# Raw-Bass kernel for the whole block: macaron FFNs, dilated attention and conformer conv with split-fp32 matmuls and hand-written semaphores

A Trainium2 kernel in raw Bass, reviewed for correctness before it was run.

## The reference

~~~python
import jax, jax.numpy as jnp
from jax import lax
import numpy as np
D_MODEL = 1024
BATCH = 1
SEQ = 1024
DEPTH = 1
D_MIX = D_MODEL
ATTN_HEADS = 8
HEAD_DIM = 64
D_ATTN = ATTN_HEADS * HEAD_DIM
D_CONV = D_MIX - D_ATTN
CONV_GROUPS = 8
CONV_K = 31
DILATED_PATTERNS = ((128, 1), (512, 4), (2048, 16))
BLK = 128
D_FF = 2816
D_IN = 3 * D_ATTN + 2 * D_CONV
EPS = 1e-6
kernel_name = "hybrid_dilated_attn_conformer_conv_macaron"
def _rms(x, g):
    xf = x.astype(jnp.float32)
    y = xf * lax.rsqrt(jnp.mean(xf * xf, axis=-1, keepdims=True) + EPS)
    return (y * g.astype(jnp.float32)).astype(x.dtype)
def _layernorm(x, g, b):
    xf = x.astype(jnp.float32)
    mu = jnp.mean(xf, axis=-1, keepdims=True)
    var = jnp.mean(jnp.square(xf - mu), axis=-1, keepdims=True)
    y = (xf - mu) * lax.rsqrt(var + EPS)
    return (y * g.astype(jnp.float32) + b.astype(jnp.float32)).astype(x.dtype)
def _swiglu(x, w_gate, w_up, w_down):
    return (jax.nn.silu(x @ w_gate) * (x @ w_up)) @ w_down
def _banded_causal_attn(q, k, v, steps):
    Bp, L, H, Dh = q.shape
    N = L // BLK
    qb = q.reshape(Bp, N, BLK, H, Dh)
    kb = k.reshape(Bp, N, BLK, H, Dh)
    vb = v.reshape(Bp, N, BLK, H, Dh)
    def with_prev(a):
        prev = jnp.concatenate([jnp.zeros_like(a[:, :1]), a[:, :-1]], axis=1)
        return jnp.concatenate([prev, a], axis=2)
    kk, vv = with_prev(kb), with_prev(vb)
    s = jnp.einsum('bnqhd,bnkhd->bnhqk', qb, kk,
                   preferred_element_type=jnp.float32) * (Dh ** -0.5)
    qi = jnp.arange(BLK)[:, None]
    ci = jnp.arange(2 * BLK)[None, :]
    dist = BLK + qi - ci
    band = (dist >= 0) & (dist <= steps)
    first = (jnp.arange(N) == 0)[:, None, None] & (ci < BLK)[None]
    mask = band[None] & jnp.logical_not(first)
    s = jnp.where(mask[None, :, None], s, jnp.float32(-1e30))
    m = jnp.max(s, axis=-1, keepdims=True)
    p = jnp.exp(s - m)
    l = jnp.sum(p, axis=-1, keepdims=True)
    o = jnp.einsum('bnhqk,bnkhd->bnqhd', (p / l).astype(v.dtype), vv,
                   preferred_element_type=jnp.float32)
    lse = (m + jnp.log(l))[..., 0]
    return o.reshape(Bp, L, H, Dh), lse.transpose(0, 1, 3, 2).reshape(Bp, L, H)
def _dilated_causal_attn(q, k, v, window, dilation):
    B, S, H, Dh = q.shape
    span = dilation * BLK
    S_pad = -(-S // span) * span
    L = S_pad // dilation
    def strided(a):
        a = jnp.pad(a, ((0, 0), (0, S_pad - S), (0, 0), (0, 0)))
        return a.reshape(B, L, dilation, H, Dh).transpose(0, 2, 1, 3, 4).reshape(B * dilation, L, H, Dh)
    o, lse = _banded_causal_attn(strided(q), strided(k), strided(v), window // dilation)
    o = o.reshape(B, dilation, L, H, Dh).transpose(0, 2, 1, 3, 4).reshape(B, S_pad, H, Dh)[:, :S]
    lse = lse.reshape(B, dilation, L, H).transpose(0, 2, 1, 3).reshape(B, S_pad, H)[:, :S]
    return o, lse
def _conformer_conv(a, gate, conv_w, conv_b, ln_g, ln_b):
    glu = a * jax.nn.sigmoid(gate)
    y = lax.conv_general_dilated(
        glu, conv_w[:, None, :], window_strides=(1,), padding=[(CONV_K - 1, 0)],
        dimension_numbers=('NWC', 'WIO', 'NWC'), feature_group_count=D_CONV)
    y = y + conv_b
    return jax.nn.silu(_layernorm(y, ln_g, ln_b))
def setup_inputs(seed: int = 0) -> dict:
    key = jax.random.key(seed)
    ks = jax.random.split(key, 20)
    L = DEPTH
    def nrm(k, shape, scale):
        return jax.random.normal(k, shape, jnp.float32) * scale
    def gain(k, shape):
        return 1.0 + 0.02 * jax.random.normal(k, shape, jnp.float32)
    return {
        "x": jax.random.normal(ks[0], (BATCH, SEQ, D_MODEL), jnp.float32),
        "ffn1_norm": gain(ks[1], (L, D_MODEL)),
        "ffn1_w_gate": nrm(ks[2], (L, D_MODEL, D_FF), D_MODEL ** -0.5),
        "ffn1_w_up": nrm(ks[3], (L, D_MODEL, D_FF), D_MODEL ** -0.5),
        "ffn1_w_down": nrm(ks[4], (L, D_FF, D_MODEL), D_FF ** -0.5),
        "mix_norm": gain(ks[5], (L, D_MODEL)),
        "w_in": nrm(ks[6], (L, D_MODEL, D_IN), D_MODEL ** -0.5),
        "q_norm": gain(ks[7], (L, HEAD_DIM)),
        "k_norm": gain(ks[8], (L, HEAD_DIM)),
        "conv_w": nrm(ks[9], (L, CONV_K, D_CONV), CONV_K ** -0.5),
        "conv_b": nrm(ks[10], (L, D_CONV), 0.02),
        "conv_ln_g": gain(ks[11], (L, D_CONV)),
        "conv_ln_b": nrm(ks[12], (L, D_CONV), 0.02),
        "w_out": nrm(ks[13], (L, D_MIX, D_MODEL), D_MIX ** -0.5),
        "ffn2_norm": gain(ks[14], (L, D_MODEL)),
        "ffn2_w_gate": nrm(ks[15], (L, D_MODEL, D_FF), D_MODEL ** -0.5),
        "ffn2_w_up": nrm(ks[16], (L, D_MODEL, D_FF), D_MODEL ** -0.5),
        "ffn2_w_down": nrm(ks[17], (L, D_FF, D_MODEL), D_FF ** -0.5),
    }
def reference(x, ffn1_norm, ffn1_w_gate, ffn1_w_up, ffn1_w_down, mix_norm, w_in, q_norm, k_norm,
              conv_w, conv_b, conv_ln_g, conv_ln_b, w_out, ffn2_norm, ffn2_w_gate, ffn2_w_up,
              ffn2_w_down):
    B, S, _ = x.shape
    h = x
    for l in range(DEPTH):
        h = h + 0.5 * _swiglu(_rms(h, ffn1_norm[l]), ffn1_w_gate[l], ffn1_w_up[l], ffn1_w_down[l])
        u = _rms(h, mix_norm[l]) @ w_in[l]
        q, k, v, ca, cg = jnp.split(
            u, np.cumsum([D_ATTN, D_ATTN, D_ATTN, D_CONV]).tolist(), axis=-1)
        q = _rms(q.reshape(B, S, ATTN_HEADS, HEAD_DIM), q_norm[l])
        k = _rms(k.reshape(B, S, ATTN_HEADS, HEAD_DIM), k_norm[l])
        v = v.reshape(B, S, ATTN_HEADS, HEAD_DIM)
        outs, lses = [], []
        for window, dilation in DILATED_PATTERNS:
            o, lse = _dilated_causal_attn(q, k, v, window, dilation)
            outs.append(o)
            lses.append(lse)
        wts = jax.nn.softmax(jnp.stack(lses, axis=0), axis=0)
        attn = jnp.sum(wts[..., None] * jnp.stack(outs, axis=0), axis=0)
        attn = attn.reshape(B, S, D_ATTN).astype(h.dtype)
        conv = _conformer_conv(ca, cg, conv_w[l], conv_b[l], conv_ln_g[l], conv_ln_b[l])
        h = h + jnp.concatenate([attn, conv], axis=-1) @ w_out[l]
        h = h + 0.5 * _swiglu(_rms(h, ffn2_norm[l]), ffn2_w_gate[l], ffn2_w_up[l], ffn2_w_down[l])
    return h
_drawn_inputs = setup_inputs
def setup_inputs(seed=0):
    import zlib
    import numpy as np
    out = dict(_drawn_inputs(seed))
    spreads = {}
    factors = {'ffn1_norm': 6.081,
     'mix_norm': 5.854,
     'q_norm': 8.0,
     'k_norm': 8.0,
     'conv_b': 29.312,
     'conv_ln_g': 47.432,
     'conv_ln_b': 56.912,
     'ffn2_norm': 7.826}
    for name, (base, spread) in spreads.items():
        noise = np.random.default_rng([zlib.crc32(name.encode()), seed]).standard_normal(out[name].shape)
        drawn = base * np.exp(spread * noise) if base else spread * noise
        out[name] = __import__('jax').numpy.asarray(drawn.astype(out[name].dtype))
    for name, factor in factors.items():
        out[name] = (out[name] * factor).astype(out[name].dtype)
    return out
~~~

## The kernel

A first version; none has passed the check yet.

The kernel runs the full layer on one core with activations kept transposed, model dimension on partitions. The fp32 operands of the weight and attention matmuls are split into float32r high and low parts, and three products restore near-fp32 accuracy. Weights stream through six slots in 1024-column units, and the residual `h` is spilled to DRAM while its buffer holds q, k and the attention output. The three dilated patterns are merged into one softmax through a table of log-multiplicities, and every engine is ordered by counting semaphores.

~~~python
import concourse.bass as bass
from concourse import mybir
from contextlib import ExitStack
F32 = mybir.dt.float32
F32R = mybir.dt.float32r
ALU = mybir.AluOpType
ACT = mybir.ActivationFunctionType
ds = bass.ds
P = 128
D = 1024
SEQ = 1024
DT = D // P
HALF = 512
FF = 2816
FT = FF // P
CHUNKS = FT // 2
HEADS, DH = 8, 64
PAIRS = HEADS // 2
TAPS = 31
EPS = 1e-6
NEG = -1e30
SLOTS = 6
UNIT = 1024
U_FFN1 = 0
U_PROJ = U_FFN1 + 6 * CHUNKS
U_V = U_PROJ + 4 * PAIRS
U_WO = U_V + 4
U_FFN2 = U_WO + DT
UNITS = U_FFN2 + 6 * CHUNKS + 4
FILL = {"ffn1": 0, "proj": CHUNKS, "v": CHUNKS + 4, "wo": CHUNKS + 5, "ffn2": CHUNKS + 7}
FILL45 = {"ffn1": 0, "ffn2": CHUNKS}
BANKUSE = {"ffn1": 0, "proj": 2 * CHUNKS, "ffn2": 2 * CHUNKS + 2 * PAIRS}
DUSE = {"ffn1": 0, "ffn2": 16 * CHUNKS}
C_G = {"ffn1": 0, "proj": 8, "ffn2": 16}
C_CW = 24
C_CB = C_CW + 4 * TAPS
C_LG = C_CB + 4
C_LB = C_LG + 4
C_QG = C_LB + 4
C_KG = C_QG + 1
C_N = C_KG + 1
def build(nc, xT, stream, smalls, ones_mean, ones_head, ones_conv, ident_in, table_in, outT):
    h_spill = nc.dram_tensor("h_spill", (P, DT * SEQ), F32).ap()
    ctx = ExitStack()
    with ctx:
        def sb(name, shape, dt):
            return ctx.enter_context(nc.sbuf_tensor(name, shape, dt))
        def sem(name):
            return ctx.enter_context(nc.semaphore(name))
        xh = sb("xh", [P, 8, SEQ], F32R)
        xl = sb("xl", [P, 8, SEQ], F32R)
        h = sb("h", [P, 8, SEQ], F32)
        wraw = sb("wraw", [P, 2, UNIT], F32)
        wh = sb("wh", [P, SLOTS, UNIT], F32R)
        wl = sb("wl", [P, SLOTS, UNIT], F32R)
        ah = sb("ah", [P, 2, SEQ], F32R)
        al = sb("al", [P, 2, SEQ], F32R)
        y = sb("y", [P, 4, SEQ], F32)
        glu = sb("glu", [P, TAPS - 1 + SEQ], F32)
        tmp = sb("tmp", [P, 4, HALF], F32)
        rt = sb("rt", [P, 4, HALF], F32)
        consts = sb("consts", [P, C_N], F32)
        eps_col = sb("eps_col", [P, 2], F32)
        negqg = sb("negqg", [P, 1], F32)
        om = sb("om", [P, P], F32)
        oh = sb("oh", [P, P], F32)
        oc = sb("oc", [P, P], F32)
        ident = sb("ident", [P, P], F32)
        negmax = sb("negmax", [P, 32], F32)
        rowsum = sb("rowsum", [P, 32], F32)
        rowinv = sb("rowinv", [P, 32], F32)
        ps = ctx.enter_context(nc.psum_tensor("ps", [P, 8, 512], F32))
        def flat(buf, first, n):
            return buf[:, first:, :].rearrange("p a n -> p (a n)")[:, 0:n]
        def th(t):
            return slice(t * HALF, (t + 1) * HALF)
        scores = [wraw[:, 0, :], wraw[:, 1, :], flat(tmp, 0, 1024), flat(rt, 0, 1024)]
        table = flat(rt, 2, 1024)
        v_hi = [flat(ah, 0, 2048), flat(al, 0, 2048)]
        v_lo = [flat(wh, 4, 2048), flat(wl, 4, 2048)]
        VEH, VOH, VEL, VOL = (wh[:, k, :] for k in range(4))
        pt_hi = [wl[:, 0, :], wl[:, 2, :]]
        pt_lo = [wl[:, 1, :], wl[:, 3, :]]
        eps_ready = sem("eps_ready")
        x_in = sem("x_in")
        c_in = sem("c_in")
        raw_in = [sem(f"raw_in{r}") for r in range(2)]
        w_hi = [sem(f"w_hi{s}") for s in range(SLOTS)]
        w_lo = [sem(f"w_lo{s}") for s in range(SLOTS)]
        done = [[sem(f"done{s}_{t}") for t in range(2)] for s in range(4)]
        down_last = sem("down_last")
        gbank = [sem(f"gbank{t}") for t in range(2)]
        ubank = [sem(f"ubank{t}") for t in range(2)]
        a_hi = [sem(f"a_hi{t}") for t in range(2)]
        a_lo = [sem(f"a_lo{t}") for t in range(2)]
        down = sem("down")
        dbank = sem("dbank")
        norms = {}
        for ph in ("ffn1", "proj", "ffn2"):
            norms[ph] = {k: sem(f"{ph}_{k}") for k in ("sq", "acc", "stat", "root", "inv", "xn", "hi", "lo0", "lo1")}
        spilled = sem("spilled")
        glu_zero = sem("glu_zero")
        tapc = sem("tapc")
        qk_sq = sem("qk_sq")
        qk_stat = sem("qk_stat")
        qk_rt = sem("qk_rt")
        qk_inv = sem("qk_inv")
        qk_n = sem("qk_n")
        qg_neg = sem("qg_neg")
        v_ready = sem("v_ready")
        v_h = sem("v_h")
        v_l = sem("v_l")
        ln = {k: sem(f"ln_{k}") for k in ("mean", "cent", "sq", "var", "root", "inv", "scaled", "out")}
        tab_in = sem("tab_in")
        v_zero = sem("v_zero")
        vs_in = sem("vs_in")
        st_hi = sem("st_hi")
        st_lo = sem("st_lo")
        st_in = [sem(f"st_in{b}") for b in range(2)]
        s_rdy = sem("s_rdy")
        x_rdy = sem("x_rdy")
        p_rdy = sem("p_rdy")
        inv_rdy = sem("inv_rdy")
        pn_rdy = sem("pn_rdy")
        t_rdy = sem("t_rdy")
        pth_rdy = sem("pth_rdy")
        ptl_rdy = sem("ptl_rdy")
        pv_rdy = sem("pv_rdy")
        o_rdy = sem("o_rdy")
        mix_hi = sem("mix_hi")
        mix_lo = sem("mix_lo")
        h_back = sem("h_back")
        wobank = sem("wobank")
        stored = sem("stored")
        def constants_there(eng):
            eng.wait_ge(c_in, 80)
        block = ctx.enter_context(nc.Block())
        NU = 32
        def unit(n):
            return n // 16, (n % 16) // 2, 1 - n % 2
        @block.sync
        def _(sp):
            def load_unit(n, r):
                src = stream[ds(n, 1), :, :].rearrange("a p n -> p (a n)")
                sp.dma_start(wraw[:, r, :], src).then_inc(raw_in[r], 16)
            sp.dma_start(om[:, :], ones_mean).then_inc(c_in, 16)
            sp.dma_start(consts[:, :], smalls).then_inc(c_in, 16)
            for t in range(2):
                for d in range(0, DT, 2):
                    sp.dma_start(h[:, d:d + 2, th(t)], xT[:, d:d + 2, th(t)]).then_inc(x_in, 16)
                if t == 0:
                    for s in range(2):
                        load_unit(s, s)
            sp.dma_start(oh[:, :], ones_head).then_inc(c_in, 16)
            sp.dma_start(oc[:, :], ones_conv).then_inc(c_in, 16)
            sp.dma_start(ident[:, :], ident_in).then_inc(c_in, 16)
            for s in range(2, 4):
                sp.wait_ge(w_lo[s - 2], 1)
                load_unit(s, s % 2)
            def ffn_loads(ph, first):
                f0, f45 = FILL[ph], FILL45[ph]
                with sp.Fori(0, CHUNKS) as i:
                    for s in (4, 5):
                        sp.wait_ge(w_lo[s - 2], i + (f0 + 1))
                        load_unit(i * 6 + (first + s), s % 2)
                    for s in range(4):
                        if s < 2:
                            sp.wait_ge(w_lo[s + 4], i + (f45 + 1))
                        else:
                            sp.wait_ge(w_lo[s - 2], i + (f0 + 2))
                        load_unit(i * 6 + (first + 6 + s), s % 2)
            def four_loads(ph, steps, first):
                f0 = FILL[ph]
                with sp.Fori(0, steps) as i:
                    for s in range(4):
                        sp.wait_ge(w_lo[(s + 2) % 4], i + (f0 + (1 if s < 2 else 2)))
                        load_unit(i * 4 + (first + 4 + s), s % 2)
            ffn_loads("ffn1", U_FFN1)
            for t in range(2):
                sp.wait_ge(dbank, 4 + 16 * (CHUNKS - 1) + 8 * (t + 1))
                sp.dma_start(h_spill.rearrange("p (d n) -> p d n", d=DT)[:, :, th(t)], h[:, :, th(t)]).then_inc(spilled, 16)
            four_loads("proj", PAIRS, U_PROJ)
            sp.wait_ge(qk_n, 4 + 4 * PAIRS)
            sp.dma_start(table, table_in).then_inc(tab_in, 16)
            sp.wait_ge(v_l, 8)
            sp.wait_ge(v_zero, 4)
            with sp.Fori(0, 2) as it:
                for b in range(2):
                    sp.wait_ge(st_lo, it * 4 + (2 * b + 2))
                    k0 = 4 * b
                    qh, ql, kh = xl[:, k0, :], xl[:, k0 + 1, :], xl[:, k0 + 2, :]
                    lo, hi = slice(0, DH), slice(DH, P)
                    for dst, src in (
                        (xh[lo, k0, :], qh[lo, :]), (xh[hi, k0, :], ql[lo, :]),
                        (xh[hi, k0 + 1, :], qh[hi, :]), (xh[lo, k0 + 1, :], ql[hi, :]),
                        (xh[lo, k0 + 2, :], kh[lo, :]), (xh[hi, k0 + 2, :], kh[lo, :]),
                        (xh[lo, k0 + 3, :], kh[hi, :]), (xh[hi, k0 + 3, :], kh[hi, :]),
                    ):
                        sp.dma_start(dst.bitcast(F32), src.bitcast(F32)).then_inc(st_in[b], 16)
                for b in range(2):
                    sp.wait_ge(pv_rdy, it * NU + (16 * b + 1))
                    for e, (dh, dl) in enumerate(((VEH, VEL), (VOH, VOL))):
                        for k, (dst, src) in enumerate(((dh, v_hi), (dl, v_lo))):
                            for q in range(2):
                                sp.dma_start(
                                    dst.bitcast(F32).rearrange("p (t c) -> p t c", c=P)[:, 4 * q:4 * q + 4, DH * e:DH * e + DH],
                                    src[q].bitcast(F32).rearrange("p (t c) -> p t c", c=HALF)[:, :, ds(it * (2 * P) + (b * P + e * DH), DH)],
                                ).then_inc(vs_in, 16)
            for d in range(DT):
                sp.wait_ge(mix_lo, 8)
                sp.dma_start(h[:, d, :], h_spill[:, d * SEQ:(d + 1) * SEQ]).then_inc(h_back, 16)
            four_loads("wo", 2, U_WO)
            ffn_loads("ffn2", U_FFN2)
            for q in range(16):
                t, d = q // 8, q % 8
                sp.wait_ge(dbank, 4 + DUSE["ffn2"] + 16 * (CHUNKS - 1) + q + 1)
                sp.dma_start(outT[:, d, th(t)], h[:, d, th(t)]).then_inc(stored, 16)
            sp.wait_ge(stored, 256)
        @block.gpsimd
        def _(pool):
            pool.memset(glu[:, 0:TAPS - 1], 0.0).then_inc(glu_zero, 1)
            def norm_sums(ph):
                m = norms[ph]
                for t in range(2):
                    acc = rt[:, 2 + t, :]
                    for d in range(1, DT):
                        pool.wait_ge(m["sq"], 8 * t + d + 1)
                        if d == 1:
                            pool.tensor_tensor(acc, tmp[:, 0, :], tmp[:, 1, :], ALU.add).then_inc(m["acc"], 1)
                        else:
                            pool.wait_ge(m["acc"], 7 * t + d - 1)
                            pool.tensor_tensor(acc, acc, tmp[:, d % 2, :], ALU.add).then_inc(m["acc"], 1)
            norm_sums("ffn1")
            norm_sums("proj")
            pool.wait_ge(done[3][1], FILL["v"] + 1)
            pool.memset(VEH.bitcast(F32).rearrange("p (t c) -> p t c", c=P)[:, :, DH:P], 0.0).then_inc(v_zero, 1)
            pool.memset(VOH.bitcast(F32).rearrange("p (t c) -> p t c", c=P)[:, :, 0:DH], 0.0).then_inc(v_zero, 1)
            pool.memset(VEL.bitcast(F32).rearrange("p (t c) -> p t c", c=P)[:, :, DH:P], 0.0).then_inc(v_zero, 1)
            pool.memset(VOL.bitcast(F32).rearrange("p (t c) -> p t c", c=P)[:, :, 0:DH], 0.0).then_inc(v_zero, 1)
            norm_sums("ffn2")
        @block.scalar
        def _(act):
            def norm_squares(ph):
                m = norms[ph]
                for t in range(2):
                    for d in range(DT):
                        if ph == "ffn1":
                            act.wait_ge(x_in, 16 * (4 * t + d // 2 + 1))
                        elif ph == "proj":
                            act.wait_ge(dbank, 4 + 16 * (CHUNKS - 1) + 8 * t + d + 1)
                        else:
                            act.wait_ge(wobank, 4 + 2 * d + t + 1)
                        q = 8 * t + d
                        if q >= 2:
                            act.wait_ge(m["acc"], 7 * t + d - 2 if d > 2 else (7 * t + 1 if d == 2 else 7 * t))
                        nc.scalar.activation(tmp[:, d % 2, :], h[:, d, th(t)], ACT.Square).then_inc(m["sq"], 1)
            def norm_rest(ph):
                m = norms[ph]
                for t in range(2):
                    act.wait_ge(m["stat"], t + 1)
                    nc.scalar.activation(rt[:, t, :], ps[:, 6 + t, :], ACT.Sqrt, bias=eps_col[:, 0:1]).then_inc(m["root"], 1)
                for t in range(2):
                    for d in range(DT):
                        act.wait_ge(m["xn"], 8 * t + d + 1)
                        nc.scalar.activation(xh[:, d, th(t)], tmp[:, 2 + d % 2, :], ACT.Copy).then_inc(m["hi"], 1)
            def ffn(ph):
                f0, f45, b0 = FILL[ph], FILL45[ph], BANKUSE[ph]
                u0 = {"ffn1": U_FFN1, "ffn2": U_FFN2}[ph]
                with act.Fori(0, CHUNKS) as i:
                    for f in range(2):
                        for t in range(2):
                            n = 2 * f + t
                            act.wait_ge(done[2 * f][t], i + (f0 + 1))
                            act.wait_ge(ubank[t], i * 2 + (b0 + f + 1))
                            nc.scalar.activation(tmp[:, t, :], ps[:, 2 * t, :], ACT.Silu).then_inc(gbank[t], 1)
                            if n == 0:
                                for s in (4, 5):
                                    act.wait_ge(down_last, i + (f45 + 1))
                                    act.wait_ge(raw_in[s % 2], i * 48 + 16 * ((u0 + s) // 2 + 1))
                                    nc.scalar.activation(wh[:, s, :], wraw[:, s % 2, :], ACT.Copy).then_inc(w_hi[s], 1)
                            act.wait_ge(ubank[t], i * 2 + (b0 + f + 2))
                            nc.scalar.activation(ah[:, f, th(t)], tmp[:, 2 + t, :], ACT.Copy).then_inc(a_hi[t], 1)
                            if t == 1:
                                for s in (2 * f, 2 * f + 1):
                                    act.wait_ge(done[s][1], i + (f0 + 1))
                                    act.wait_ge(raw_in[s % 2], i * 48 + 16 * ((u0 + 6 + s) // 2 + 1))
                                    nc.scalar.activation(wh[:, s, :], wraw[:, s % 2, :], ACT.Copy).then_inc(w_hi[s], 1)
            act.sem_inc(down_last, 1)
            for t in range(2):
                act.sem_inc(ubank[t], 1)
            act.wait_ge(eps_ready, 2)
            norm_squares("ffn1")
            for s in range(4):
                act.wait_ge(raw_in[s % 2], 16 * (s // 2 + 1))
                nc.scalar.activation(wh[:, s, :], wraw[:, s % 2, :], ACT.Copy).then_inc(w_hi[s], 1)
            norm_rest("ffn1")
            ffn("ffn1")
            norm_squares("proj")
            norm_rest("proj")
            f0, b0 = FILL["proj"], BANKUSE["proj"]
            act.wait_ge(spilled, 32)
            with act.Fori(0, PAIRS) as i:
                for t in range(2):
                    act.wait_ge(done[0][t], i + (f0 + 1))
                    act.wait_ge(ubank[t], i * 2 + (b0 + 1))
                    nc.scalar.activation(tmp[:, t, :], ps[:, 2 * t, :], ACT.Sigmoid).then_inc(gbank[t], 1)
                for s in (0, 1):
                    act.wait_ge(done[s][1], i + (f0 + 1))
                    act.wait_ge(raw_in[s % 2], i * 32 + 16 * ((U_PROJ + 4 + s) // 2 + 1))
                    nc.scalar.activation(wh[:, s, :], wraw[:, s % 2, :], ACT.Copy).then_inc(w_hi[s], 1)
                for t in range(2):
                    constants_there(act)
                    act.wait_ge(done[2][t], i + (f0 + 1))
                    act.wait_ge(ubank[t], i * 2 + (b0 + 2))
                    nc.scalar.activation(h[:, ds(i * 2, 1), th(t)].rearrange("p a n -> p (a n)"), ps[:, 2 * t, :], ACT.Copy).then_inc(qk_sq, 1)
                    nc.scalar.activation(tmp[:, t, :], ps[:, 2 * t, :], ACT.Square).then_inc(gbank[t], 1)
                    constants_there(act)
                    act.wait_ge(done[3][t], i + (f0 + 1))
                    nc.scalar.activation(h[:, ds(i * 2 + 1, 1), th(t)].rearrange("p a n -> p (a n)"), ps[:, 2 * t + 1, :], ACT.Copy).then_inc(qk_sq, 1)
                    nc.scalar.activation(tmp[:, 2 + t, :], ps[:, 2 * t + 1, :], ACT.Square).then_inc(ubank[t], 1)
                for s in (2, 3):
                    act.wait_ge(done[s][1], i + (f0 + 1))
                    act.wait_ge(raw_in[s % 2], i * 32 + 16 * ((U_PROJ + 4 + s) // 2 + 1))
                    nc.scalar.activation(wh[:, s, :], wraw[:, s % 2, :], ACT.Copy).then_inc(w_hi[s], 1)
                for n in range(4):
                    act.wait_ge(qk_stat, i * 4 + (n + 1))
                    act.wait_ge(qk_n, i * 4 + (n + 1))
                    if n % 2 == 0:
                        nc.scalar.activation(rt[:, n, :], ps[:, 4 + n, :], ACT.Sqrt, scale=64.0, bias=eps_col[:, 1:2]).then_inc(qk_rt, 1)
                    else:
                        nc.scalar.activation(rt[:, n, :], ps[:, 4 + n, :], ACT.Sqrt, bias=eps_col[:, 0:1]).then_inc(qk_rt, 1)
            for tt in range(8):
                if tt in (3, 7):
                    act.wait_ge(done[3][tt // 4], FILL["v"] + 1)
                else:
                    act.wait_ge(v_ready, tt + 1 - (tt > 3))
                nc.scalar.activation(v_hi[tt // 4][:, (tt % 4) * 512:(tt % 4 + 1) * 512], ps[:, 4 + tt % 4, :], ACT.Copy).then_inc(v_h, 1)
            for t in range(2):
                for k in range(4):
                    act.wait_ge(ln["cent"], 4 * t + k + 1)
                    q = 4 * t + k
                    if q >= 2:
                        act.wait_ge(ln["var"], q - 1)
                    nc.scalar.activation(tmp[:, 2 + k % 2, :], y[:, k, th(t)], ACT.Square).then_inc(ln["sq"], 1)
            for t in range(2):
                act.wait_ge(ln["var"], 4 * t + 4)
                act.wait_ge(ln["cent"], 8)
                nc.scalar.activation(tmp[:, t, :], ps[:, 2 + t, :], ACT.Sqrt, bias=eps_col[:, 0:1]).then_inc(ln["root"], 1)
            for t in range(2):
                for k in range(4):
                    act.wait_ge(ln["scaled"], 4 * t + k + 1)
                    nc.scalar.activation(y[:, k, th(t)], y[:, k, th(t)], ACT.Silu, bias=consts[:, C_LB + k:C_LB + k + 1]).then_inc(ln["out"], 1)
            act.wait_ge(qk_n, 4 + 4 * PAIRS)
            act.wait_ge(ln["out"], 8)
            act.wait_ge(done[3][1], FILL["v"] + 1)
            with act.Fori(0, 2) as it:
                for b in range(2):
                    for which, dst in ((0, 0), (1, 2)):
                        src = h[:, ds(it * 4 + (2 * b + which), 1), :].rearrange("p a n -> p (a n)")
                        nc.scalar.activation(xl[:, 4 * b + dst, :], src, ACT.Copy).then_inc(st_hi, 1)
                def probs_hi(n):
                    b, i, e = unit(n)
                    nk = (i + 1) * P
                    act.wait_ge(t_rdy, it * NU + (n + 1))
                    if n >= 2:
                        act.wait_ge(pv_rdy, it * NU + n)
                    nc.scalar.activation(pt_hi[n % 2][:, 0:nk], flat(ps, 4, nk), ACT.Copy).then_inc(pth_rdy, 1)
                def head_out(n):
                    b, i, e = unit(n)
                    m = n // 2
                    constants_there(act)
                    act.wait_ge(pv_rdy, it * NU + (n + 2))
                    dst = h[:, ds(it * 4 + 2 * b, 1), i * P:(i + 1) * P].rearrange("p a n -> p (a n)")
                    nc.scalar.activation(dst, ps[:, 6 + m % 2, 0:P], ACT.Copy).then_inc(o_rdy, 1)
                for n in range(NU + 2):
                    if n < NU:
                        b, i, e = unit(n)
                        nk = (i + 1) * P
                        act.wait_ge(x_rdy, it * NU + (n + 1))
                        nc.scalar.activation(scores[n % 4][:, 0:nk], scores[n % 4][:, 0:nk], ACT.Exp, bias=negmax[:, n:n + 1],
                                             scale=-1.0, accum_out=rowsum[:, n:n + 1]).then_inc(p_rdy, 1)
                    if 1 <= n <= NU:
                        probs_hi(n - 1)
                    if n >= 2 and (n - 2) % 2 == 1:
                        head_out(n - 2)
            act.wait_ge(ptl_rdy, 2 * NU)
            act.wait_ge(pv_rdy, 2 * NU + 1)
            for s in range(2):
                act.dma_start(wraw[:, s, :], stream[U_WO + s, :, :]).then_inc(raw_in[s], 16)
            def wo_unit(s):
                act.wait_ge(raw_in[s % 2], 16 * ((U_WO + s) // 2 + 1))
                nc.scalar.activation(wh[:, s, :], wraw[:, s % 2, :], ACT.Copy).then_inc(w_hi[s], 1)
            def mix(m):
                act.wait_ge(o_rdy, 32)
                src = h[:, 2 * m, :] if m < 4 else y[:, m - 4, :]
                nc.scalar.activation(xh[:, m, :], src, ACT.Copy).then_inc(mix_hi, 1)
            for m in range(DT):
                if m == 2:
                    wo_unit(0)
                    wo_unit(1)
                mix(m)
            for s in (2, 3):
                act.wait_ge(w_lo[s - 2], FILL["wo"] + 1)
                act.dma_start(wraw[:, s % 2, :], stream[U_WO + s, :, :]).then_inc(raw_in[s % 2], 16)
                wo_unit(s)
            f0 = FILL["wo"]
            with act.Fori(0, 2) as i:
                for s in range(4):
                    act.wait_ge(done[s][1], i + (f0 + 1))
                    act.wait_ge(raw_in[s % 2], i * 32 + 16 * ((U_WO + 4 + s) // 2 + 1))
                    nc.scalar.activation(wh[:, s, :], wraw[:, s % 2, :], ACT.Copy).then_inc(w_hi[s], 1)
            norm_squares("ffn2")
            norm_rest("ffn2")
            ffn("ffn2")
        @block.vector
        def _(dve):
            def lo_part(s, value):
                dve.wait_ge(w_hi[s], value)
                nc.vector.tensor_tensor(wl[:, s, :], wraw[:, s % 2, :], wh[:, s, :].bitcast(F32), ALU.subtract).then_inc(w_lo[s], 1)
            def norm(ph):
                m = norms[ph]
                for t in range(2):
                    dve.wait_ge(m["root"], t + 1)
                    nc.vector.reciprocal(rt[:, t, :], rt[:, t, :]).then_inc(m["inv"], 1)
                    for d in range(DT):
                        q = 8 * t + d
                        dve.wait_ge(m["inv"], t + 1)
                        g = C_G[ph] + d
                        nc.vector.scalar_tensor_tensor(out=tmp[:, 2 + d % 2, :], in0=h[:, d, th(t)], scalar=consts[:, g:g + 1],
                                                       in1=rt[:, t, :], op0=ALU.mult, op1=ALU.mult).then_inc(m["xn"], 1)
                        dve.wait_ge(m["hi"], q + 1)
                        nc.vector.tensor_tensor(xl[:, d, th(t)], tmp[:, 2 + d % 2, :], xh[:, d, th(t)].bitcast(F32),
                                                ALU.subtract).then_inc(m[f"lo{t}"], 1)
            def ffn(ph):
                f0, f45, b0, d0 = FILL[ph], FILL45[ph], BANKUSE[ph], DUSE[ph]
                with dve.Fori(0, CHUNKS) as i:
                    def gated(f, t):
                        dve.wait_ge(gbank[t], i * 2 + (b0 + f + 2))
                        dve.wait_ge(done[2 * f + 1][t], i + (f0 + 1))
                        nc.vector.tensor_tensor(tmp[:, 2 + t, :], tmp[:, t, :], ps[:, 2 * t + 1, :], ALU.mult).then_inc(ubank[t], 1)
                        dve.wait_ge(a_hi[t], i * 2 + (b_ffn + f + 1))
                        nc.vector.tensor_tensor(al[:, f, th(t)], tmp[:, 2 + t, :], ah[:, f, th(t)].bitcast(F32),
                                                ALU.subtract).then_inc(a_lo[t], 1)
                    def add_down(q):
                        t, d = q // 8, q % 8
                        if q == 15:
                            dve.wait_ge(down_last, i + (f45 + 2))
                        else:
                            dve.wait_ge(down, i * 15 + (15 * d0 // 16 + q + 1))
                        nc.vector.scalar_tensor_tensor(out=h[:, d, th(t)], in0=ps[:, 4 + q % 4, :], scalar=0.5,
                                                       in1=h[:, d, th(t)], op0=ALU.mult, op1=ALU.add).then_inc(dbank, 1)
                    b_ffn = {"ffn1": 0, "ffn2": 2 * CHUNKS}[ph]
                    gated(0, 0)
                    lo_part(4, i + (f45 + 1))
                    lo_part(5, i + (f45 + 1))
                    gated(0, 1)
                    lo_part(0, i + (f0 + 2))
                    lo_part(1, i + (f0 + 2))
                    gated(1, 0)
                    gated(1, 1)
                    for q in range(16):
                        add_down(q)
                        if q == 3:
                            lo_part(2, i + (f0 + 2))
                            lo_part(3, i + (f0 + 2))
            nc.vector.memset(eps_col[:, 0:1], EPS).then_inc(eps_ready, 1)
            nc.vector.memset(eps_col[:, 1:2], 64 * EPS).then_inc(eps_ready, 1)
            dve.sem_inc(qk_n, 4)
            dve.wait_ge(c_in, 80)
            nc.vector.tensor_scalar(negqg[:, :], consts[:, C_QG:C_QG + 1], -1.0, None, ALU.mult).then_inc(qg_neg, 1)
            for s in range(4):
                lo_part(s, 1)
            norm("ffn1")
            ffn("ffn1")
            norm("proj")
            f0, b0 = FILL["proj"], BANKUSE["proj"]
            dve.wait_ge(qg_neg, 1)
            dve.wait_ge(glu_zero, 1)
            with dve.Fori(0, PAIRS) as i:
                for t in range(2):
                    dve.wait_ge(gbank[t], i * 2 + (b0 + 2))
                    dve.wait_ge(done[1][t], i + (f0 + 1))
                    nc.vector.tensor_tensor(glu[:, TAPS - 1 + t * HALF:TAPS - 1 + (t + 1) * HALF], tmp[:, t, :], ps[:, 2 * t + 1, :],
                                            ALU.mult).then_inc(ubank[t], 1)
                lo_part(0, i + (f0 + 2))
                lo_part(1, i + (f0 + 2))
                ytile = y[:, ds(i, 1), :].rearrange("p a n -> p (a n)")
                for k in range(TAPS):
                    if k == 0:
                        dve.wait_ge(ubank[1], i * 2 + (b0 + 2))
                        nc.vector.tensor_scalar(ytile, glu[:, 0:SEQ], consts[:, ds(i * TAPS + C_CW, 1)], consts[:, ds(i + C_CB, 1)],
                                                ALU.mult, ALU.add).then_inc(tapc, 1)
                    else:
                        dve.wait_ge(tapc, i * TAPS + k)
                        nc.vector.scalar_tensor_tensor(out=ytile, in0=glu[:, k:k + SEQ], scalar=consts[:, ds(i * TAPS + (C_CW + k), 1)],
                                                       in1=ytile, op0=ALU.mult, op1=ALU.add).then_inc(tapc, 1)
                    if k == 18:
                        lo_part(2, i + (f0 + 2))
                        lo_part(3, i + (f0 + 2))
                for n in range(4):
                    t, which = n // 2, n % 2
                    dve.wait_ge(qk_rt, i * 4 + (n + 1))
                    nc.vector.reciprocal(rt[:, n, :], rt[:, n, :]).then_inc(qk_inv, 1)
                for n in range(4):
                    t, which = n // 2, n % 2
                    dve.wait_ge(qk_inv, i * 4 + (n + 1))
                    tile = h[:, ds(i * 2 + which, 1), th(t)].rearrange("p a n -> p (a n)")
                    gain = consts[:, C_KG:C_KG + 1] if which else negqg[:, 0:1]
                    nc.vector.scalar_tensor_tensor(out=tile, in0=tile, scalar=gain, in1=rt[:, n, :], op0=ALU.mult,
                                                   op1=ALU.mult).then_inc(qk_n, 1)
            for tt in range(8):
                dve.wait_ge(v_h, tt + 1)
                c = slice((tt % 4) * 512, (tt % 4 + 1) * 512)
                nc.vector.tensor_tensor(v_lo[tt // 4][:, c], ps[:, 4 + tt % 4, :], v_hi[tt // 4][:, c].bitcast(F32),
                                        ALU.subtract).then_inc(v_l, 1)
            for t in range(2):
                dve.wait_ge(ln["mean"], t + 1)
                for k in range(4):
                    nc.vector.tensor_tensor(y[:, k, th(t)], y[:, k, th(t)], ps[:, t, :], ALU.subtract).then_inc(ln["cent"], 1)
            for t in range(2):
                dve.wait_ge(ln["root"], t + 1)
                nc.vector.reciprocal(tmp[:, t, :], tmp[:, t, :]).then_inc(ln["inv"], 1)
                dve.wait_ge(ln["inv"], t + 1)
                dve.wait_ge(ln["sq"], 8)
                for k in range(4):
                    nc.vector.scalar_tensor_tensor(out=y[:, k, th(t)], in0=y[:, k, th(t)], scalar=consts[:, C_LG + k:C_LG + k + 1],
                                                   in1=tmp[:, t, :], op0=ALU.mult, op1=ALU.mult).then_inc(ln["scaled"], 1)
            dve.wait_ge(tab_in, 16)
            with dve.Fori(0, 2) as it:
                for b in range(2):
                    for which, hi_at, lo_at in ((0, 0, 1), (1, 2, 3)):
                        dve.wait_ge(st_hi, it * 4 + (2 * b + which + 1))
                        src = h[:, ds(it * 4 + (2 * b + which), 1), :].rearrange("p a n -> p (a n)")
                        nc.vector.tensor_tensor(xl[:, 4 * b + lo_at, :], src, xl[:, 4 * b + hi_at, :].bitcast(F32),
                                                ALU.subtract).then_inc(st_lo, 1)
                def masked(n):
                    b, i, e = unit(n)
                    nk = (i + 1) * P
                    constants_there(dve)
                    dve.wait_ge(s_rdy, it * NU + (n + 1))
                    if n >= 4:
                        dve.wait_ge(t_rdy, it * NU + (n - 3))
                    nc.vector.tensor_tensor_reduce(scores[n % 4][:, 0:nk], flat(ps, 2 * (n % 2), nk), table[:, SEQ - nk:SEQ], 1.0, 3e38,
                                                   ALU.add, ALU.min, negmax[:, n:n + 1]).then_inc(x_rdy, 1)
                def normalised(n):
                    b, i, e = unit(n)
                    nk = (i + 1) * P
                    dve.wait_ge(p_rdy, it * NU + (n + 1))
                    nc.vector.reciprocal(rowinv[:, n:n + 1], rowsum[:, n:n + 1]).then_inc(inv_rdy, 1)
                    dve.wait_ge(inv_rdy, it * NU + (n + 1))
                    nc.vector.tensor_scalar(scores[n % 4][:, 0:nk], scores[n % 4][:, 0:nk], rowinv[:, n:n + 1], None,
                                            ALU.mult).then_inc(pn_rdy, 1)
                def probs_lo(n):
                    b, i, e = unit(n)
                    nk = (i + 1) * P
                    dve.wait_ge(pth_rdy, it * NU + (n + 1))
                    nc.vector.tensor_tensor(pt_lo[n % 2][:, 0:nk], flat(ps, 4, nk), pt_hi[n % 2][:, 0:nk].bitcast(F32),
                                            ALU.subtract).then_inc(ptl_rdy, 1)
                for n in range(NU + 2):
                    if n < NU:
                        masked(n)
                    if 1 <= n <= NU:
                        normalised(n - 1)
                    if n >= 2:
                        probs_lo(n - 2)
            def mix(m):
                dve.wait_ge(mix_hi, m + 1)
                src = h[:, 2 * m, :] if m < 4 else y[:, m - 4, :]
                nc.vector.tensor_tensor(xl[:, m, :], src, xh[:, m, :].bitcast(F32), ALU.subtract).then_inc(mix_lo, 1)
            f0 = FILL["wo"]
            for m in range(DT):
                if m == 2:
                    lo_part(0, f0 + 1)
                    lo_part(1, f0 + 1)
                mix(m)
            for s in (2, 3):
                lo_part(s, f0 + 1)
            with dve.Fori(0, 2) as i:
                for s in range(4):
                    for t in range(2):
                        dve.wait_ge(done[s][t], i + (f0 + 1))
                        dve.wait_ge(h_back, i * 64 + 16 * (s + 1))
                        tile = h[:, ds(i * 4 + s, 1), th(t)].rearrange("p a n -> p (a n)")
                        nc.vector.tensor_tensor(tile, ps[:, 4 + (2 * s + t) % 4, :], tile, ALU.add).then_inc(wobank, 1)
                    lo_part(s, i + (f0 + 2))
            norm("ffn2")
            ffn("ffn2")
        @block.tensor
        def _(pe):
            def three(out, lhs_hi, lhs_lo, rhs_hi, rhs_lo, start, stop):
                nc.tensor.matmul(out, lhs_hi, rhs_hi, start=start, stop=False)
                nc.tensor.matmul(out, lhs_hi, rhs_lo, start=False, stop=False)
                return nc.tensor.matmul(out, lhs_lo, rhs_hi, start=False, stop=stop)
            def norm_stats(ph):
                m = norms[ph]
                for t in range(2):
                    pe.wait_ge(m["acc"], 7 * (t + 1))
                    nc.tensor.matmul(ps[:, 6 + t, :], om[:, :], rt[:, 2 + t, :], start=True, stop=True).then_inc(m["stat"], 1)
            def column(bank, s, t, ready=None):
                for d in range(DT):
                    if ready is not None:
                        pe.wait_ge(ready, d + 1)
                    c = slice(d * P, (d + 1) * P)
                    mm = three(ps[:, bank, :], wh[:, s, c], wl[:, s, c], xh[:, d, th(t)], xl[:, d, th(t)], d == 0, d == DT - 1)
                return mm
            def ffn(ph):
                f0, f45, b0, d0 = FILL[ph], FILL45[ph], BANKUSE[ph], DUSE[ph]
                b_ffn = {"ffn1": 0, "ffn2": 2 * CHUNKS}[ph]
                with pe.Fori(0, CHUNKS) as i:
                    for f in range(2):
                        for t in range(2):
                            ready = norms[ph][f"lo{t}"] if f == 0 else None
                            pe.wait_ge(gbank[t], i * 2 + (b0 + f + 1))
                            if t == 0:
                                pe.wait_ge(w_lo[2 * f], i + (f0 + 1))
                            column(2 * t, 2 * f, t, ready).then_inc(done[2 * f][t], 1)
                            pe.wait_ge(ubank[t], i * 2 + (b0 + f + 1))
                            if t == 0:
                                pe.wait_ge(w_lo[2 * f + 1], i + (f0 + 1))
                            column(2 * t + 1, 2 * f + 1, t).then_inc(done[2 * f + 1][t], 1)
                    for q in range(16):
                        t, d = q // 8, q % 8
                        if q == 0:
                            pe.wait_ge(w_lo[4], i + (f45 + 1))
                            pe.wait_ge(w_lo[5], i + (f45 + 1))
                        if d == 0:
                            pe.wait_ge(a_lo[t], i * 2 + (b_ffn + 2))
                        pe.wait_ge(dbank, i * 16 + (d0 + q + 1))
                        c = slice(d * P, (d + 1) * P)
                        for f in range(2):
                            mm = three(ps[:, 4 + q % 4, :], wh[:, 4 + f, c], wl[:, 4 + f, c], ah[:, f, th(t)], al[:, f, th(t)], f == 0, f == 1)
                        mm.then_inc(down_last if q == 15 else down, 1)
            for t in range(2):
                pe.sem_inc(gbank[t], 1)
            pe.sem_inc(dbank, 4)
            pe.sem_inc(wobank, 4)
            pe.sem_inc(pv_rdy, 1)
            pe.wait_ge(c_in, 80)
            norm_stats("ffn1")
            ffn("ffn1")
            norm_stats("proj")
            f0, b0 = FILL["proj"], BANKUSE["proj"]
            with pe.Fori(0, PAIRS) as i:
                for part in range(2):
                    for t in range(2):
                        ready = norms["proj"][f"lo{t}"] if part == 0 else None
                        pe.wait_ge(gbank[t], i * 2 + (b0 + part + 1))
                        if t == 0:
                            pe.wait_ge(w_lo[2 * part], i + (f0 + 1))
                        column(2 * t, 2 * part, t, ready).then_inc(done[2 * part][t], 1)
                        pe.wait_ge(ubank[t], i * 2 + (b0 + part + 1))
                        if t == 0:
                            pe.wait_ge(w_lo[2 * part + 1], i + (f0 + 1))
                        column(2 * t + 1, 2 * part + 1, t).then_inc(done[2 * part + 1][t], 1)
                for n in range(4):
                    t, which = n // 2, n % 2
                    pe.wait_ge((ubank if which else gbank)[t], i * 2 + (b0 + 3))
                    nc.tensor.matmul(ps[:, 4 + n, :], oh[:, :], tmp[:, 2 * which + t, :], start=True, stop=True).then_inc(qk_stat, 1)
            pe.wait_ge(qk_rt, 4 * PAIRS)
            for tt in range(8):
                if tt >= 4:
                    pe.wait_ge(v_l, tt - 3)
                for d in range(DT):
                    s, r = d // 2, d % 2
                    if tt == 0 and r == 0:
                        pe.wait_ge(w_lo[s], FILL["v"] + 1)
                    c = slice(tt * P, (tt + 1) * P)
                    w = slice(r * 512, (r + 1) * 512)
                    mm = three(ps[:, 4 + tt % 4, :], xh[:, d, c], xl[:, d, c], wh[:, s, w], wl[:, s, w], d == 0, d == DT - 1)
                    if tt in (3, 7) and r == 1:
                        mm.then_inc(done[s][tt // 4], 1)
                if tt not in (3, 7):
                    mm.then_inc(v_ready, 1)
            pe.wait_ge(tapc, PAIRS * TAPS)
            for t in range(2):
                for k in range(4):
                    mm = nc.tensor.matmul(ps[:, t, :], oc[:, :], y[:, k, th(t)], start=(k == 0), stop=(k == 3))
                mm.then_inc(ln["mean"], 1)
            for t in range(2):
                for k in range(4):
                    pe.wait_ge(ln["sq"], 4 * t + k + 1)
                    nc.tensor.matmul(ps[:, 2 + t, :], oc[:, :], tmp[:, 2 + k % 2, :], start=(k == 0), stop=(k == 3)).then_inc(ln["var"], 1)
            pe.wait_ge(ln["root"], 2)
            with pe.Fori(0, 2) as it:
                def score(n):
                    b, i, e = unit(n)
                    if n % 16 == 0:
                        pe.wait_ge(st_in[b], it * 128 + 128)
                    if n >= 2:
                        pe.wait_ge(x_rdy, it * NU + (n - 1))
                    nk = (i + 1) * P
                    rows = slice(DH * e, DH * e + DH)
                    q = slice(i * P, (i + 1) * P)
                    for c in range(0, nk, 512):
                        w = min(512, nk - c)
                        out = ps[:, 2 * (n % 2) + c // 512, 0:w]
                        nc.tensor.matmul(out, xh[:, 4 * b + e, q], xh[:, 4 * b + 2 + e, c:c + w], start=True, stop=False)
                        mm = nc.tensor.matmul(out, xl[rows, 4 * b, q], xl[rows, 4 * b + 3, c:c + w], start=False, stop=True)
                    mm.then_inc(s_rdy, 1)
                def turn(n):
                    b, i, e = unit(n)
                    pe.wait_ge(pn_rdy, it * NU + (n + 1))
                    if n >= 1:
                        pe.wait_ge(ptl_rdy, it * NU + n)
                    for j in range(i + 1):
                        mm = nc.tensor.transpose(ps[:, 4 + j // 4, (j % 4) * P:(j % 4 + 1) * P], scores[n % 4][:, j * P:(j + 1) * P],
                                                 ident[:, :])
                    mm.then_inc(t_rdy, 1)
                def weighted(n):
                    b, i, e = unit(n)
                    m = n // 2
                    if n % 16 == 0:
                        pe.wait_ge(vs_in, it * 256 + 128 * (b + 1))
                    pe.wait_ge(ptl_rdy, it * NU + (n + 1))
                    if e == 1 and m >= 2:
                        pe.wait_ge(o_rdy, it * 16 + (m - 1))
                    vh, vl = (VOH, VOL) if e else (VEH, VEL)
                    for j in range(i + 1):
                        c = slice(j * P, (j + 1) * P)
                        mm = three(ps[:, 6 + m % 2, 0:P], vh[:, c], vl[:, c], pt_hi[n % 2][:, c], pt_lo[n % 2][:, c],
                                   e == 1 and j == 0, e == 0 and j == i)
                    mm.then_inc(pv_rdy, 1)
                score(0)
                for n in range(NU + 2):
                    if n + 1 < NU:
                        score(n + 1)
                    if 1 <= n <= NU:
                        turn(n - 1)
                    if n >= 2:
                        weighted(n - 2)
            f0 = FILL["wo"]
            pe.wait_ge(o_rdy, 32)
            with pe.Fori(0, 2) as i:
                for s in range(4):
                    pe.wait_ge(w_lo[s], i + (f0 + 1))
                    for t in range(2):
                        pe.wait_ge(wobank, i * 8 + (2 * s + t + 1))
                        ready = mix_lo if s == 0 and t == 0 else None
                        column(4 + (2 * s + t) % 4, s, t, ready).then_inc(done[s][t], 1)
            norm_stats("ffn2")
            ffn("ffn2")
def kernel(**inputs):
    import numpy as np
    import concourse.bacc as bacc
    from concourse.bass_utils import run_bass_kernel_spmd
    w = {k: np.asarray(v) for k, v in inputs.items()}
    def columns(m):
        return m.reshape(DT, P, -1, P).transpose(2, 1, 0, 3).reshape(-1, P, UNIT)
    def ffn_units(gate, up, down):
        g, u, d = columns(gate), columns(up), down.reshape(FT, P, UNIT)
        return [x for c in range(CHUNKS) for x in (g[2 * c], u[2 * c], g[2 * c + 1], u[2 * c + 1], d[2 * c], d[2 * c + 1])]
    w_in = columns(w["w_in"][0])
    v_units = w["w_in"][0][:, 1024:1536].reshape(4, 2, P, 512).transpose(0, 2, 1, 3).reshape(4, P, UNIT)
    units = ffn_units(w["ffn1_w_gate"][0], w["ffn1_w_up"][0], w["ffn1_w_down"][0])
    for p in range(PAIRS):
        units += [w_in[16 + p], w_in[12 + p], w_in[p], w_in[4 + p]]
    units += list(v_units)
    units += list(columns(w["w_out"][0]))
    units += ffn_units(w["ffn2_w_gate"][0], w["ffn2_w_up"][0], w["ffn2_w_down"][0])
    units += [np.zeros((P, UNIT), np.float32)] * 4
    def tiles(v):
        return v.reshape(-1, P).T
    smalls = np.concatenate([
        tiles(w["ffn1_norm"][0]), tiles(w["mix_norm"][0]), tiles(w["ffn2_norm"][0]),
        w["conv_w"][0].reshape(TAPS, 4, P).transpose(2, 1, 0).reshape(P, 4 * TAPS),
        tiles(w["conv_b"][0]), tiles(w["conv_ln_g"][0]), tiles(w["conv_ln_b"][0]),
        np.tile(w["q_norm"][0], 2)[:, None], np.tile(w["k_norm"][0], 2)[:, None]], axis=1)
    head = np.arange(P) // DH
    same_head = np.where(head[:, None] == head[None, :], 1.0 / DH, 0.0).astype(np.float32)
    dist = np.arange(P)[:, None] + (SEQ - P) - np.arange(SEQ)[None, :]
    count = sum(((dist >= 0) & (dist <= window) & (dist % step == 0)).astype(int)
                for window, step in ((128, 1), (512, 4), (2048, 16)))
    table = np.where(count > 0, -np.log(np.maximum(count, 1)), -NEG).astype(np.float32)
    arrays = {
        "xT": w["x"][0].T.reshape(DT, P, SEQ).transpose(1, 0, 2),
        "stream": np.stack(units),
        "smalls": smalls,
        "ones_mean": np.full((P, P), 1.0 / D, np.float32),
        "ones_head": same_head,
        "ones_conv": np.full((P, P), 1.0 / 512, np.float32),
        "ident": np.eye(P, dtype=np.float32),
        "table": table,
    }
    arrays = {f"in_{k}": np.ascontiguousarray(v) for k, v in arrays.items()}
    nc = bacc.Bacc("TRN2", target_bir_lowering=False, num_devices=1)
    args = [nc.dram_tensor(k, a.shape, mybir.dt.from_np(a.dtype), kind="ExternalInput").ap() for k, a in arrays.items()]
    args.append(nc.dram_tensor("outT", (P, DT, SEQ), F32, kind="ExternalOutput").ap())
    build(nc, *args)
    r = run_bass_kernel_spmd(nc, [arrays], core_ids=[0])
    out = r.results[0]["outT"]
    return out.transpose(1, 0, 2).reshape(D, SEQ).T.reshape(1, SEQ, D)
~~~

## The check

The check is the build for the chip, then a run in the instruction-level simulator with its race detector on. The run must end, and the outputs must be finite and agree with the reference within bounds. The ways it can end:

A. it passes
B. a data race: two accesses to the same memory (SBUF, PSUM or DRAM) that nothing orders, a PSUM bank conflict among them
C. a semaphore race: a wait that different increments can meet, or an increment or clear that is not ordered with a wait and can change what the wait sees
D. deadlock or hang: instructions wait on each other for ever, whether the build finds the cycle, the simulator stops, or the run times out
E. NaN or inf turns up in an output or on the way
F. wrong values: finite, but they differ from the reference by more than the check allows
G. a read of memory that was never written or still holds another tile's data, or an access out of bounds
H. the build refuses the kernel: no space, an operand or instruction that the hardware rules do not allow, or a check of the builder such as low-precision accumulation
I. the chip stops the program with an error

## The review, before the run

**Least trusted: the PSUM hand-over from ffn1 to the "proj" norm.** In `add_down(q)`, DVE reads `ps[:, 4 + q % 4, :]`, so bank 6 serves q = 2, 6, 10 and 14. After the FFN loop PE runs `norm_stats("proj")`, whose t = 0 matmul writes `ps[:, 6 + t, :]`, which is bank 6. That write must follow DVE's read for q = 14 of chunk 10, when `dbank` = 4+160+15 = 179.

- PE's last `dbank` wait is `i * 16 + (d0 + q + 1)` with i = 10, q = 15, so 176. The four pre-credited counts leave only q ≤ 11 proved.
- The only later wait is `pe.wait_ge(m["acc"], 7 * (t + 1))`, so 7. Pool reaches 7 after eight squares.
- For t = 0, d = 7, ACT waits `4 + 16 * (CHUNKS - 1) + 8 * t + d + 1` = 172, which proves only q ≤ 7.
- No other edge reaches PE: `down_last` is PE's own increment, and the next chunk's wait on it does not exist.

DVE's read for q = 14 and PE's overwrite of bank 6 are therefore unordered. In practice the six q = 15 matmuls probably cover the read, but that is timing, not order. By the Trainium skill (PSUM page), two engines in one bank and quadrant at once is a collision.

For t = 1, `acc` ≥ 14 implies `dbank` ≥ 180, so bank 7 is safe. The wo → ffn2 hand-over is also safe. There d = 7, t = 0 waits `wobank` ≥ 19, which is exactly the last bank 6 read.

**Second doubt: shared DMA semaphores.** Eight x loads are in flight on `x_in`, while ACT waits for partial counts, `16 * (4 * t + d // 2 + 1)`. `h_back` has the same form, `i * 64 + 16 * (s + 1)`, with eight loads in flight. The Trainium skill (DMA page) says completion is not FIFO per issuing engine. If the detector does not treat one queue as ordered, this fails first as a semaphore race. The other DMA semaphores are sound: `c_in` is awaited at 80, `spilled` at 32, `st_in[b]` in full 128s, and `raw_in[r]` has one transfer in flight. The `vs_in` batches are separated by `pv_rdy`.

**Checked and found safe**
- Weight slots: w_lo reaches 12 after ffn1, 16 after proj, 17 at wo entry and 19 at ffn2, matching `FILL`. `done` is 11, 15, 16, 18. Unit u always uses raw u%2, with count 16(u//2+1).
- gbank/ubank: 23 after ffn1 and 31 after proj, matching `BANKUSE`.
- `ah`/`al` reuse: ACT passes `down_last` before the next chunk's copies.
- `h` overwrite by q/k: `spilled` ≥ 32, and done[2] follows both lo waits.
- Norm temporaries: the `acc` waits cover both `tmp` slots, and Pool's RAW on `acc` is awaited.
- V: banks return through `v_l`. V storage in `ah`, `al` and slots 4–5 is free after ffn1.
- Attention: score banks 0–3 return through `x_rdy`, transposes through `ptl_rdy`, output banks through `o_rdy`. At it = 1, ACT's program order covers banks 6/7. Stepping PE, ACT and DVE through n shows no cycle.
- Stacking: xh holds qh|ql against kh|kh, and the 64-row matmul adds qh·kl. The zeroed V halves allow one accumulation across the two heads.
- Maths: the sign flip, 1/8 scale, `-log(count)` table and its slice give dist = query − key. Merging patterns by count equals softmax over lse.
- SBUF: about 212,108 bytes per partition against about 212,800 usable, so tight but fitting. There are about 105 semaphores.
- Uninitialised memory: the `glu` prefix, V halves, eps columns and trailing zero units are all written.

Some build risk remains from fp32 DMA and memset writers into float32r operands through `bitcast`, and from the `tensor_tensor_reduce` call.

Chances: A 9%, B 48%, C 25%, D 3%, E 2%, F 3%, G 2%, H 7%, I 1%.

Forecast: B.

## The result

The version failed with a semaphore race.

~~~text
SemaphoreRace: Activation (I-596) waits for semaphore $101 x_in >= 16, which can be met by SP (I-54) (incremented it to 16) and also by SP (I-62) (incremented it to 112): on hardware the wait may pass after either.
~~~

## The repair

A later version passed the same check. Against the failing version:

~~~diff
--- before.py
+++ after.py
@@ -82,7 +82,7 @@
         pt_hi = [wl[:, 0, :], wl[:, 2, :]]
         pt_lo = [wl[:, 1, :], wl[:, 3, :]]
         eps_ready = sem("eps_ready")
-        x_in = sem("x_in")
+        x_in = [[sem(f"x_in{t}_{d}") for d in range(4)] for t in range(2)]
         c_in = sem("c_in")
         raw_in = [sem(f"raw_in{r}") for r in range(2)]
         w_hi = [sem(f"w_hi{s}") for s in range(SLOTS)]
@@ -117,6 +117,7 @@
         st_hi = sem("st_hi")
         st_lo = sem("st_lo")
         st_in = [sem(f"st_in{b}") for b in range(2)]
+        carried = sem("carried")
         s_rdy = sem("s_rdy")
         x_rdy = sem("x_rdy")
         p_rdy = sem("p_rdy")
@@ -147,7 +148,7 @@
             sp.dma_start(consts[:, :], smalls).then_inc(c_in, 16)
             for t in range(2):
                 for d in range(0, DT, 2):
-                    sp.dma_start(h[:, d:d + 2, th(t)], xT[:, d:d + 2, th(t)]).then_inc(x_in, 16)
+                    sp.dma_start(h[:, d:d + 2, th(t)], xT[:, d:d + 2, th(t)]).then_inc(x_in[t][d // 2], 16)
                 if t == 0:
                     for s in range(2):
                         load_unit(s, s)
@@ -245,7 +246,7 @@
                 for t in range(2):
                     for d in range(DT):
                         if ph == "ffn1":
-                            act.wait_ge(x_in, 16 * (4 * t + d // 2 + 1))
+                            act.wait_ge(x_in[t][d // 2], 16)
                         elif ph == "proj":
                             act.wait_ge(dbank, 4 + 16 * (CHUNKS - 1) + 8 * t + d + 1)
                         else:
@@ -258,7 +259,7 @@
                 m = norms[ph]
                 for t in range(2):
                     act.wait_ge(m["stat"], t + 1)
-                    nc.scalar.activation(rt[:, t, :], ps[:, 6 + t, :], ACT.Sqrt, bias=eps_col[:, 0:1]).then_inc(m["root"], 1)
+                    nc.scalar.activation(rt[:, t, :], ps[:, 2 * t, :], ACT.Sqrt, bias=eps_col[:, 0:1]).then_inc(m["root"], 1)
                 for t in range(2):
                     for d in range(DT):
                         act.wait_ge(m["xn"], 8 * t + d + 1)
@@ -536,10 +537,9 @@
                 def masked(n):
                     b, i, e = unit(n)
                     nk = (i + 1) * P
-                    constants_there(dve)
-                    dve.wait_ge(s_rdy, it * NU + (n + 1))
-                    if n >= 4:
-                        dve.wait_ge(t_rdy, it * NU + (n - 3))
+                    if n < 3:
+                        dve.wait_ge(s_rdy, it * NU + (n + 1))
+                        nc.vector.memset(rowinv[:, n:n + 1], 0.0).then_inc(carried, 1)
                     nc.vector.tensor_tensor_reduce(scores[n % 4][:, 0:nk], flat(ps, 2 * (n % 2), nk), table[:, SEQ - nk:SEQ], 1.0, 3e38,
                                                    ALU.add, ALU.min, negmax[:, n:n + 1]).then_inc(x_rdy, 1)
                 def normalised(n):
@@ -554,6 +554,8 @@
                     b, i, e = unit(n)
                     nk = (i + 1) * P
                     dve.wait_ge(pth_rdy, it * NU + (n + 1))
+                    if n + 3 < NU:
+                        dve.wait_ge(s_rdy, it * NU + (n + 4))
                     nc.vector.tensor_tensor(pt_lo[n % 2][:, 0:nk], flat(ps, 4, nk), pt_hi[n % 2][:, 0:nk].bitcast(F32),
                                             ALU.subtract).then_inc(ptl_rdy, 1)
                 for n in range(NU + 2):
@@ -579,7 +581,7 @@
                 for s in range(4):
                     for t in range(2):
                         dve.wait_ge(done[s][t], i + (f0 + 1))
-                        dve.wait_ge(h_back, i * 64 + 16 * (s + 1))
+                        dve.wait_ge(h_back, 16 * DT)
                         tile = h[:, ds(i * 4 + s, 1), th(t)].rearrange("p a n -> p (a n)")
                         nc.vector.tensor_tensor(tile, ps[:, 4 + (2 * s + t) % 4, :], tile, ALU.add).then_inc(wobank, 1)
                     lo_part(s, i + (f0 + 2))
@@ -595,7 +597,7 @@
                 m = norms[ph]
                 for t in range(2):
                     pe.wait_ge(m["acc"], 7 * (t + 1))
-                    nc.tensor.matmul(ps[:, 6 + t, :], om[:, :], rt[:, 2 + t, :], start=True, stop=True).then_inc(m["stat"], 1)
+                    nc.tensor.matmul(ps[:, 2 * t, :], om[:, :], rt[:, 2 + t, :], start=True, stop=True).then_inc(m["stat"], 1)
             def column(bank, s, t, ready=None):
                 for d in range(DT):
                     if ready is not None:
~~~

## Which parts matter

Each of these was run through the same check:

- only the part of the repair at lines 557 to 557 (from `nc.vector.tensor_tensor(pt_lo[n % 2][:, 0:nk], flat(ps, 4, nk), pt_hi[`) of the failing version: failed with a semaphore race, as before
- only the part of the repair at lines 582 to 598 (from `dve.wait_ge(h_back, i * 64 + 16 * (s + 1))`) of the failing version: failed with a semaphore race, as before
- the repair without its part at lines 261 to 542 (from `nc.scalar.activation(rt[:, t, :], ps[:, 6 + t, :], ACT.Sqrt, bias=eps_`) of the failing version: read memory that it had not written, or went out of bounds ("RuntimeError: Attempt to read data for psum tensor ps (id: 1) accessed memory that's uninitialized")
- the repair without its part at lines 557 to 557 (from `nc.vector.tensor_tensor(pt_lo[n % 2][:, 0:nk], flat(ps, 4, nk), pt_hi[`) of the failing version: failed with a data race ("PsumBankConflict: PSUM bank conflict (core 0): DVE READ(ps) and the earlier PE WRITE(ps) both use PSUM bank 2, partitions 0-31, and nothing orders them: the earlier instruction is PE instruction #4172 and engine DVE is only synchronized with PE instructions through #4171. Two engines may not access one 2048-byte PSUM bank within the same 32-partition quadrant at the same time, reads included and whether or not their bytes overlap (here partitions 0-127 on PE and 0-127 on DVE): the bank is one single-ported RAM per partition and the hardware does not arbi")
- the repair without its part at lines 582 to 598 (from `dve.wait_ge(h_back, i * 64 + 16 * (s + 1))`) of the failing version: read memory that it had not written, or went out of bounds ("RuntimeError: Attempt to read data for psum tensor ps (id: 1) accessed memory that's uninitialized")

## Why

**The fault.** SP loads the input with eight DMAs that all count into one semaphore: `sp.dma_start(h[:, d:d + 2, th(t)], xT[:, d:d + 2, th(t)]).then_inc(x_in, 16)`. Two weight loads sit between the halves, and no wait separates any of these transfers. All eight can be in flight together, taking `x_in` from 0 to 128.

ACT treats the count as a position in that sequence: `act.wait_ge(x_in, 16 * (4 * t + d // 2 + 1))`. At t = 0 with d = 0 or 1 the value is 16, meant as "the first load has landed". A count of 16 does not say which load supplied it.

**The message.** The loads would bring `x_in` to 16, 32, 48 and 64 for t = 0, then 80, 96, 112 and 128 for t = 1. I-54, "incremented it to 16", is the first load. I-62, "incremented it to 112", is the seventh in that count: t = 1, d = 4. The numbering agrees: I-54 to I-57 for t = 0, two weight loads, then I-60, I-61 and I-62. No wait orders the seventh load after the first, so its increments can also count towards a wait for 16. ACT could then square columns of `h` that have not arrived.

**What removes it.** The first, third and fourth hunks replace `x_in` by `x_in[t][d // 2]`, one semaphore per load, and ACT waits `act.wait_ge(x_in[t][d // 2], 16)`. Each semaphore now receives 16 once, from the load that fills exactly the columns read next. That is a cure. No run applies this part alone or omits it alone. However, both runs that lacked it failed with a semaphore race, as before, and none of the three that had it reported one.

**The same pattern later.** `dve.wait_ge(h_back, i * 64 + 16 * (s + 1))` reads partial counts while the eight reloads of `h` share `h_back`. The repair waits for `16 * DT`, which is all of them. By the same reasoning this is a cure, but no run isolates it.

**The other lines.**
- The norm statistics move from banks `6 + t` to `2 * t`, written by PE and read by ACT. This has nothing to do with `x_in`. Removing either half made the run read uninitialised PSUM, because writer and reader then named different banks. Those runs show only that the two lines belong together.
- By reading, the move closes an unordered reuse of bank 6. DVE's `add_down(14)` of the last ffn1 chunk may still be reading bank 6 when the proj statistics overwrite it, since PE knows only `dbank` ≥ 176. In the new place ACT's own order protects banks 0 and 2. No run kept both the writer and the reader on the old banks with `x_in` mended, so it is not shown that the checker would have objected.
- In `masked`, the wait on `s_rdy` stays only for n < 3. From n = 3 on, the wait added in `probs_lo` stands in for it. Omitting line 557 therefore gave the PSUM bank 2 conflict. That conflict comes from dropping half of the repair and is not in the failing version.

**Not settled.** The evidence does not show why the tool named I-62 rather than another later load. It does not show whether the old `masked` waits or the old statistics banks would have failed next, nor what the `carried` memsets are needed for.

## On a chip

Yes, it could do harm: the Trainium skill's DMA page says completion is not in order per issuing engine, and reports stale partitions when two transfers in flight shared one semaphore. By the code, the Square reads for the first norm could then use bytes that have not landed and give a wrong mean square. DVE's later reads of `h` are covered, since ACT's last `x_in` wait is for all 128 and precedes its Sqrt.

## The review in hindsight

The review named the cause but chose another letter. It quoted the right wait, `16 * (4 * t + d // 2 + 1)`, noted that eight loads were in flight, and cited the rule that completion is not FIFO per issuing engine. It then left the matter open: "If the detector does not treat one queue as ordered, this fails first as a semaphore race." It gave C 25% and B 48%.

That condition deserved an answer. SP issues all eight loads with no wait between them, and the cited rule denies the only order that could excuse the counts. The review itself said the semaphore race would then come first: the `x_in` wait stands in the first norm, while its bank 6 suspicion lies beyond all eleven ffn1 chunks.

The bank 6 argument is still unordered by reading, and the repair moves those statistics to other banks. No run tests it. The companion doubt about `h_back` was also changed by the repair, though no run isolates it.

## What to carry to other kernels

For each semaphore that DMAs increment, count how many transfers can be in flight on it at once. If more than one, a wait that counts only some of those in flight does not say which transfers have landed; give each transfer its own semaphore where the consumer must start early. Issuing all of them from one engine does not cure this: completion is not FIFO per issuing engine. When several suspicions survive, rank them by which wait the program reaches first.
